# A change to a kernel

A Trainium2 kernel in raw Bass for eight cores. Each change is traced through the code before it is run; then its result is given, and at the end why.

## The inputs

From the reference program:

~~~python
D_MODEL = 1024
BATCH = 8
SEQ = 2048
DEPTH = 1
DEC_BATCH = 32
DEC_SEQ = 32
PAST_LEN = 2048
CHUNK = 64
D_MIX = D_MODEL
RET_WIDTH = D_MIX // 2
RET_HEADS = 4
RET_DK = RET_WIDTH // RET_HEADS
RET_DV = RET_WIDTH // RET_HEADS
RET_ROPE_BASE = 10000.0
ATT_WIDTH = D_MIX - RET_WIDTH
ATT_HEADS = 8
ATT_DH = ATT_WIDTH // ATT_HEADS
ATT_ROT = ATT_DH // 4
IDX_HEADS = 8
IDX_DH = 64
IDX_ROT = IDX_DH // 4
TOPK_MAX = 256
ROPE_THETA = 500000.0
Q_BLOCK = 128
D_FF = 2816
LN_EPS = 1e-5
ALPHA = (2.0 * DEPTH) ** 0.25
BETA = (8.0 * DEPTH) ** -0.25
NEG = -1e30
IN_SIZES = (RET_WIDTH, RET_WIDTH, RET_HEADS * RET_DV, RET_HEADS * RET_DV,
            ATT_WIDTH, ATT_WIDTH, ATT_WIDTH, IDX_HEADS * IDX_DH, IDX_DH, IDX_HEADS)
IN_BETA = (1.0, 1.0, BETA, 1.0, 1.0, 1.0, BETA, 1.0, 1.0, 1.0)
D_IN = sum(IN_SIZES)
F32 = jnp.float32
def setup_inputs(seed: int = 0) -> dict:
    key = jax.random.key(seed)
    ks = jax.random.split(key, 32)
    nrm = jax.random.normal
    d_in_scale = jnp.asarray(np.concatenate([np.full((s,), b, np.float32) for s, b in zip(IN_SIZES, IN_BETA)]))
    return {
        'x_prompt': nrm(ks[0], (BATCH, SEQ, D_MODEL), F32),
        'x_sample': nrm(ks[1], (DEC_BATCH, DEC_SEQ, D_MODEL), F32),
        'c_prompt': nrm(ks[2], (BATCH, D_MODEL), F32),
        'c_sample': nrm(ks[3], (DEC_BATCH, D_MODEL), F32),
        'cache_k': nrm(ks[4], (DEPTH, DEC_BATCH, PAST_LEN, ATT_HEADS, ATT_DH), F32),
        'cache_v': nrm(ks[5], (DEPTH, DEC_BATCH, PAST_LEN, ATT_HEADS, ATT_DH), F32),
        'cache_idx_k': nrm(ks[6], (DEPTH, DEC_BATCH, PAST_LEN, IDX_DH), F32),
        'state_ret': nrm(ks[7], (DEPTH, DEC_BATCH, RET_HEADS, RET_DK, RET_DV), F32),
        'w_cond': nrm(ks[8], (DEPTH, D_MODEL, 9 * D_MODEL), F32) * (0.1 * D_MODEL ** -0.5),
        'b_cond': nrm(ks[9], (DEPTH, 9 * D_MODEL), F32) * 0.01,
        'ffn1_w_gate': nrm(ks[10], (DEPTH, D_MODEL, D_FF), F32) * D_MODEL ** -0.5,
        'ffn1_w_up': nrm(ks[11], (DEPTH, D_MODEL, D_FF), F32) * D_MODEL ** -0.5,
        'ffn1_w_down': nrm(ks[12], (DEPTH, D_FF, D_MODEL), F32) * (BETA * D_FF ** -0.5),
        'ln1_g': 1.0 + 0.02 * nrm(ks[13], (DEPTH, D_MODEL), F32),
        'ln1_b': 0.02 * nrm(ks[14], (DEPTH, D_MODEL), F32),
        'w_in': nrm(ks[15], (DEPTH, D_MODEL, D_IN), F32) * (D_MODEL ** -0.5) * d_in_scale,
        'w_out': nrm(ks[16], (DEPTH, D_MIX, D_MODEL), F32) * (BETA * D_MIX ** -0.5),
        'ln2_g': 1.0 + 0.02 * nrm(ks[17], (DEPTH, D_MODEL), F32),
        'ln2_b': 0.02 * nrm(ks[18], (DEPTH, D_MODEL), F32),
        'ffn2_w_gate': nrm(ks[19], (DEPTH, D_MODEL, D_FF), F32) * D_MODEL ** -0.5,
        'ffn2_w_up': nrm(ks[20], (DEPTH, D_MODEL, D_FF), F32) * D_MODEL ** -0.5,
        'ffn2_w_down': nrm(ks[21], (DEPTH, D_FF, D_MODEL), F32) * (BETA * D_FF ** -0.5),
        'ln3_g': 1.0 + 0.02 * nrm(ks[22], (DEPTH, D_MODEL), F32),
        'ln3_b': 0.02 * nrm(ks[23], (DEPTH, D_MODEL), F32),
    }
~~~

## The kernel

This version passes the check below. Parts that the changes do not touch are left out, as marked.

~~~python
import contextlib
import itertools
import numpy as np
import concourse.bass as bass
import concourse.mybir as mybir
from concourse.bass_utils import run_bass_kernel_spmd
F32 = mybir.dt.float32
BF16 = mybir.dt.bfloat16
AF = mybir.ActivationFunctionType
ALU = mybir.AluOpType
NT = 17
D = 1024
DFF = 2816
NFC = 22
DIN = 4168
ALPHA = 2.0 ** 0.25
# ... lines 17 to 43 left out
    for kind in range(2):
# ... lines 45 to 83 left out
OUT_SHAPES = {
    "y": [NT * 128, D], "newk": [NT * 128, 512], "newv": [NT * 128, 512], "newik": [NT * 128, 64],
# ... lines 86 to 93 stand in the diff
    "p2_ld", "pa_sb", "pc_sb", "pg_ps", "pv_ps", "q_ld", "q_st", "rc_ld", "rl_r", "rl_v", "rl_x", "rp_p", "rp_v", "rr_p",
    "rr_v", "rt_a", "rt_ps", "rx_ps", "rx_sb", "s0_ld", "s0_st", "s0_v", "s0b", "s32", "sbf", "sc_ps", "sg", "silu", "sn_ld",
    "sn_st", "st0", "st1", "st2", "st3", "st_out", "stm", "th", "thr", "tp_ps", "tp_sb", "up_ps", "vaug", "vs0", "vs1",
# ... lines 97 to 102 left out
    A = {}
    for n, s in IN_SHAPES.items():
        A[n] = nc.dram_tensor(n, s, F32, kind="ExternalInput").ap()
    for n, s in CONST_SHAPES.items():
        A[n] = nc.dram_tensor("k_" + n, s, F32, kind="ExternalInput").ap()
    for n, s in OUT_SHAPES.items():
        A[n] = nc.dram_tensor(n, s, F32, kind="ExternalOutput").ap()
# ... lines 110 to 127 left out
def _emit(nc, A, es0):
    pe, act, dve, pool, sp = nc.tensor, nc.scalar, nc.vector, nc.gpsimd, nc.sync
    s = {n: es0.enter_context(nc.semaphore(n)) for n in SEM_NAMES}
    serial = itertools.count()
    def sb(es, name, shape, dt=F32):
        return es.enter_context(nc.sbuf_tensor("s%d_%s" % (next(serial), name), shape, dt))
    def ps(es, name, shape, dt=F32):
        return es.enter_context(nc.psum_tensor("p%d_%s" % (next(serial), name), shape, dt))
    identf = sb(es0, "identf", [128, 128])
    identb = sb(es0, "identb", [128, 128], BF16)
    MODT = sb(es0, "MODT", [128, 72, 5])
# ... lines 139 to 141 left out
    X2S = nc.dram_tensor("x2s_scratch", [NT * 128, D], F32).ap()
    ORS = nc.dram_tensor("ors_scratch", [NT, 128, 512], BF16).ap()
    QTS = nc.dram_tensor("qts_scratch", [NT, 128, 512], BF16).ap()
# ... lines 145 to 156 stand in the diff
        with contextlib.ExitStack() as es:
            c5 = sb(es, "c5", [5, D])
            sc = sb(es, "sc", [5, D], BF16)
            scT = sb(es, "scT", [128, 8, 5], BF16)
            bcn = sb(es, "bcn", [72, 128])
            bT = sb(es, "bT", [128, 72])
            WC = [sb(es, "WC%d" % i, [128, 8, D], BF16) for i in range(2)]
            tps = ps(es, "tps", [128, 8, 8], BF16)
            bps = ps(es, "bps", [128, 72])
# ... lines 166 to 171 left out
            def cond_pool():
                for j in range(9):
                    if j >= 2:
                        pool.wait_ge(s["c_mps"], 8 * (j - 1))
                    pool.dma_start(out=WC[j % 2][:], in_=wc_v[:, :, j * D:(j + 1) * D]).then_inc(s[wcs[j % 2]], 16)
# ... lines 177 to 198 stand in the diff
                        for kc in range(8):
                            i = pe.matmul(mps[:, j * 8 + c, :], lhsT=WC[j % 2][:, kc, c * 128:(c + 1) * 128], rhs=scT[:, kc, :],
                                          start=(kc == 0), stop=(kc == 7))
                        i.then_inc(s["c_mps"], 1)
# ... lines 203 to 209 stand in the diff
                    dve.tensor_scalar_add(out=MODT[:, j * 8:(j + 1) * 8, :], in0=MODT[:, j * 8:(j + 1) * 8, :],
                                          scalar1=1.0).then_inc(s["c_modt"], 1)
                for j in (2, 5, 8):
                    dve.tensor_scalar(out=MODT[:, j * 8:(j + 1) * 8, :], in0=MODT[:, j * 8:(j + 1) * 8, :], scalar1=1.0,
                                      scalar2={2: 0.5, 5: 1.0, 8: 0.25}[j], op0=ALU.add, op1=ALU.mult).then_inc(s["c_modt"], 1)
# ... lines 215 to 221 left out
    def post_dve(P, t, q, yps, T, st, mv):
        kind = 0 if t < 16 else 1
        if q >= 2:
            dve.wait_ge(s["x_new"], q - 1)
        for half in range(2):
# ... lines 227 to 233 left out
        for half in range(2):
# ... lines 235 to 253 left out
        sp.dma_start(out=P["LNG"][:], in_=A[lng].partition_broadcast(128)).then_inc(s["ln_ldg"], 16)
        sp.dma_start(out=P["LNB"][:], in_=A[lnb].partition_broadcast(128)).then_inc(s["ln_ldb"], 16)
    def gate_pe(k, banks, GROW, SEL):
        jg = (2, 5, 8)[k]
        for half in range(2):
# ... lines 259 to 268 left out
        for half in range(2):
# ... lines 270 to 275 left out
        P["GB"] = sb(es, "GB", [128, 2, D])
# ... lines 277 to 286 left out
            WD = sb(es, "WD", [128, NFC, D], BF16)
            WG = [sb(es, "WG%d" % i, [128, 8, 256], BF16) for i in range(2)]
            WU = [sb(es, "WU%d" % i, [128, 8, 256], BF16) for i in range(2)]
            xmT = sb(es, "xmT", [128, 8, 768], BF16)
            H = sb(es, "H", [128, NFC, 768], BF16)
# ... lines 292 to 450 left out
    def mix_stage(P, K):
        WO, kT, Vaug, ikT2, IWA = K["WO"], K["kT"], K["Vaug"], K["ikT2"], K["IW"]
        with contextlib.ExitStack() as es:
# ... lines 454 to 512 left out
            def g_done(e, name, p):
                n = gu[(name, p)]
                e.wait_ge(s[gsb[n % 2]], n // 2 + 1)
# ... lines 516 to 790 left out
            def mix_pool():
# ... lines 792 to 809 left out
                for r in range(1, NT + 2):
# ... lines 811 to 820 left out
                    if b == 8:
                        pool.wait_ge(s["s0_st"], 64)
                        pool.wait_ge(s["op_ps"], 1)
# ... lines 824 to 832 stand in the diff
                        pool.tensor_scalar(out=hve[:], in0=hmv[:, :, 1], scalar1=LN_EPS, scalar2=None, op0=ALU.add).then_inc(s["hr"], 1)
                        pool.wait_ge(s["hr"], 2 * c + 1)
                        pool.wait_ge(s["orb"], 2 * (c - 1)) if c >= 2 else None
                        pool.tensor_tensor(out=hrs[c % 2][:], in0=hve[:], in1=MHALF[:], op=ALU.pow).then_inc(s["hr"], 1)
# ... lines 837 to 933 left out
    def core_stage(P, K):
        WO, kT, Vaug, ikT2, IWA = K["WO"], K["kT"], K["Vaug"], K["ikT2"], K["IW"]
        with contextlib.ExitStack() as es:
# ... lines 937 to 943 left out
            MT = sb(es, "MT", [128, 16, 128], BF16)
# ... lines 945 to 950 left out
# ... lines 951 to 957 stand in the diff
            LN = {n: sb(es, n, [128, D]) for n in ("LNG", "LNB", "LNG3", "LNB3")}
            SR = sb(es, "SR", [128, NFC * D], BF16)
# ... lines 960 to 974 stand in the diff
            G = [ps(es, "G%d" % i, [128, 512]) for i in range(2)]
# ... lines 976 to 990 left out
# ... lines 991 to 999 stand in the diff
# ... lines 1000 to 1015 left out
            class Uses:
                def __init__(self):
# ... lines 1018 to 1033 stand in the diff
                    i = pe.transpose(Gb[u.g % 2][0:128, q, 0:src.shape[0]], src, identb[0:src.shape[0], 0:src.shape[0]])
                i.then_inc(s["gg_ps"], 1)
                u.g += 1
            def g_act(u, dst, n):
                act.wait_ge(s["gg_ps"], u.g + 1)
                act.copy(out=dst, in_=Gb[u.g % 2][:, 0:n, :] if n > 1 else Gb[u.g % 2][:, 0, :]).then_inc(s[gsb[u.g % 2]], 1)
                u.g += 1
            def g_dve(u, dst, n):
                dve.wait_ge(s["gg_ps"], u.g + 1)
                dve.tensor_copy(out=dst, in_=Gb[u.g % 2][:, 0:n, :] if n > 1 else Gb[u.g % 2][:, 0, :]).then_inc(s[gsb[u.g % 2]], 1)
                u.g += 1
# ... lines 1045 to 1202 left out
                    dve.tensor_reduce(out=BS[:, 0:1], in_=MX[p % 2][:, 0:nch], axis=mybir.AxisListType.X, op=ALU.max).then_inc(s["bq"], 1)
                    dve.tensor_reduce(out=BS[:, 1:2], in_=x[:, 0:320], axis=mybir.AxisListType.X, op=ALU.min).then_inc(s["bq"], 1)
                    dve.wait_ge(s["bq"], b + 2)
                    dve.tensor_tensor(out=BS[:, 2:3], in0=BS[:, 0:1], in1=BS[:, 1:2], op=ALU.subtract).then_inc(s["bq"], 1)
# ... lines 1207 to 1209 left out
                    dve.tensor_scalar(out=HK[:], in0=POW2[:], scalar1=BS[:, 2:3], scalar2=None, op0=ALU.mult).then_inc(s["bq"], 1)
                    dve.wait_ge(s["bq"], b + 4)
                    dve.tensor_tensor(out=BS[:, 3:4], in0=BS[:, 1:2], in1=HK[:, 0:1], op=ALU.add).then_inc(s["bq"], 1)
# ... lines 1213 to 1222 left out
                            dve.tensor_tensor(out=BS[:, 7:8], in0=BS[:, 3:4], in1=HK[:, it + 1:it + 2], op=ALU.subtract).then_inc(s["bq"], 1)
# ... lines 1224 to 1341 left out
            def s2m_act(p, u):
# ... lines 1343 to 1355 left out
                    return
# ... lines 1357 to 1366 stand in the diff
                t = SEQ[p]
                units, m0 = steps_of(t), u.m
                for step in range(len(units) + 3):
                    if step < len(units):
# ... lines 1371 to 1376 left out
                        act.activation(out=ev, in_=wv, func=AF.Exp, scale=0.125).then_inc(s["w_sb"], 1)
# ... lines 1378 to 1380 left out
                u.s2_w[p] = u.w
# ... lines 1382 to 1388 stand in the diff
                            g_dve(u, MTs[:, j0:j0 + 4, :], 4)
# ... lines 1390 to 1393 left out
                    u.mt[p] = u.g
# ... lines 1395 to 1407 stand in the diff
                    g_done(dve, n)
# ... lines 1409 to 1429 left out
                        dve.tensor_tensor(out=ev, in0=ev, in1=bc(MT[:, j:j + nk, :], 2, [128, nk, 4, 128]), op=ALU.mult).then_inc(s["mk"], 1)
# ... lines 1431 to 1522 left out
            def s2s_act(b, u):
                for n5 in range(5):
                    nk = 4 if n5 < 4 else 1
                    kv = 4 * b + n5
                    if nk == 4:
                        for k in range(4):
                            if k % 2 == 0:
                                if kv >= 2:
                                    act.wait_ge(s["w_ps"], u.kq[kv - 2])
                                g_act(u, kTs[kv % 2][:, k, :, :], 4)
                            else:
                                u.g += 1
                            yield
                    u.kq[kv if nk == 4 else -1] = u.w + 1
                    if nk == 4:
# ... lines 1538 to 1543 left out
                    act.activation(out=ev, in_=wv, func=AF.Exp, scale=0.125).then_inc(s["w_sb"], 1)
                    u.m += 1
                    u.w += 1
                    yield
                yield
                act.wait_ge(s["gg_ps"], u.g + 1)
                act.copy(out=OTs[:, :, 32 * b:32 * b + 32].rearrange("p (h i) q -> p i h q", h=2),
                         in_=Gb[u.g % 2][:, 0:2, 0:64].rearrange("p i (h q) -> p i h q", h=2)).then_inc(s[gsb[u.g % 2]], 1)
                u.g += 1
                u.ots[b] = u.g
                yield
            def s2s_dve(b, u):
# ... lines 1556 to 1563 left out
                late = None
                for n5 in range(5):
                    nk = 4 if n5 < 4 else 1
                    kv = 4 * b + n5
                    if nk == 4:
                        for k in range(4):
                            if k == 0 and late:
                                mask(*late)
                                late = None
# ... lines 1573 to 1640 left out
            def rb_pe(p, u):
# ... lines 1642 to 1656 left out
                for half in range(2):
                    g_free(u)
                    for c in range(8):
                        lhs = OR[:, c, :] if c < 4 else (OTs if p == 0 else OT)[:, c - 4, :]
# ... lines 1661 to 1666 stand in the diff
                yield
                yield
                for half in range(2):
                    pe.wait_ge(s["rl_x"], 4 * k + 4)
                    g_free(u)
                    for q in range(4):
                        kc = 4 * half + q
# ... lines 1674 to 1678 left out
                u.rb += 1
                yield
            def rb_dve(p, u):
# ... lines 1682 to 1718 stand in the diff
                u.rb += 1
                yield
            def rb_pool(p, u):
                k = u.rb
                m = mv[k % 2]
                if p:
                    u.g += 1
# ... lines 1726 to 1739 stand in the diff
                yield
# ... lines 1741 to 1757 left out
            def rb_act(p, u):
                k = u.rb
                late_act(u)
                if p:
                    if k:
                        act.wait_ge(s["gg_ps"], u.yl)
                    g_act(u, OT[:], 4)
                    u.ot[p] = u.g
# ... lines 1766 to 1776 stand in the diff
                    late_act(u)
                    if half == 0 and k:
                        act.wait_ge(s["xm_st"], 16 * k)
                    act.wait_ge(s["gg_ps"], u.g + 1)
                    for q in range(4):
                        kc = 4 * half + q
                        for (m, c0, c1) in seq_cols(SEQ[p]):
                            i = act.activation(out=XMo[:, kc, c0:c1], in_=G[u.g % 2][:, q * 128 + c0:q * 128 + c1], func=AF.Identity,
                                               scale=MODT[:, 56 + kc, m:m + 1], bias=MODT[:, 48 + kc, m:m + 1])
# ... lines 1786 to 1791 left out
            def rb_sp(p, u):
# ... lines 1793 to 1818 left out
                g_done(sp, u.g - 1)
                g_done(sp, u.g - 2)
                sp.dma_start(out=XMS[t], in_=XMo[:].rearrange("p a b -> p (a b)")).then_inc(s["xm_st"], 16)
# ... lines 1822 to 1836 stand in the diff
                return 7.0 * k[0] + 3.2 * k[1] + (19000 if k[1] > 256 else 0) + 7.6 * k[2] + 3000
            FSTEPS, done = [], 0
            for r in range(NT + 3):
# ... lines 1840 to 1842 left out
                else:
# ... lines 1844 to 1976 stand in the diff
                    pool.wait_ge(s["f_r"], 2 * q + 2)
                    pool.tensor_scalar(out=m[:, 3:4], in0=m[:, 0:1], scalar1=m[:, 2:3], scalar2=-1.0,
                                       op0=ALU.mult, op1=ALU.mult).then_inc(s["f_x"], 1)
                    pool.wait_ge(s["f_x"], 4 * q + 1)
                    pool.tensor_scalar(out=x[:], in0=x[:], scalar1=m[:, 2:3], scalar2=m[:, 3:4], op0=ALU.mult, op1=ALU.add).then_inc(s["f_x"], 1)
                    pool.wait_ge(s["f_x"], 4 * q + 2)
                    pool.tensor_tensor(out=x[:], in0=x[:], in1=LN["LNG3"][:], op=ALU.mult).then_inc(s["f_x"], 1)
                    pool.wait_ge(s["f_x"], 4 * q + 3)
                    pool.tensor_tensor(out=x[:], in0=x[:], in1=LN["LNB3"][:], op=ALU.add).then_inc(s["f_x"], 1)
                wd_v = A["f2d"].rearrange("(c p) n -> p c n", p=128)
                pool.wait_ge(s["gg_ps"], u.g)
# ... lines 1988 to 2004 stand in the diff
                    yield
            def ff_sp(u):
# ... lines 2007 to 2016 left out
                def store_y(q):
                    t = tile_of(q)
                    sp.wait_ge(s["f_x"], 4 * q + 4)
                    sp.dma_start(out=A["y"][t * 128:(t + 1) * 128, :], in_=XF[q % 2][:]).then_inc(s[fys[q % 2]], 16)
                    if q + 2 < NT:
# ... lines 2022 to 2057 stand in the diff
                for _ in range(4):
# ... lines 2059 to 2242 left out
~~~

## The check

Each version is built for the chip and then run in the instruction-level simulator with its race detector on. The run must end, and the outputs must be finite and agree with the reference within bounds. A version can fail by a data race, a semaphore race, a deadlock, NaN or inf, wrong values, a read of memory that it has not written, or a refusal by the build. The simulator fills memory that was never written with NaN and refuses most reads of bytes that still belong to an earlier tile.

## Change 1, to the kernel above

~~~diff
--- before.py
+++ after.py
@@ -86,8 +86,8 @@
     "stp": [4, 128, 128], "sts": [4, 4, 128, 128],
 }
 SEM_NAMES = (
-    "ac_ld", "bis", "bq", "c_bc", "c_bps", "c_bt", "c_c5", "c_eps", "c_idb", "c_idf", "c_ld", "c_modt", "c_mps", "c_sct",
-    "c_silu", "c_tps", "c_wc0", "c_wc1", "ci_ld0", "ci_ld1", "cn_ld", "dg_ps", "diag", "f_r", "f_v", "f_x", "fin", "fs",
+    "ac_ld", "bis", "bq", "c_bc", "c_bps", "c_c5", "c_eps", "c_idf", "c_ld", "c_modt", "c_mps", "c_act",
+    "c_tps", "c_wc0", "c_wc1", "ci_ld0", "ci_ld1", "cn_ld", "dg_ps", "diag", "f_r", "f_v", "f_x", "fin", "fs", "ge_fr0", "ge_fr1", "ge_m",
     "fs_st", "ga_sb", "gb_ps", "gb_sb", "gbl", "gbs", "gc_sb", "gg_ps", "gr_ps", "gr_sb", "gu_a", "gu_b", "h", "hn", "hr",
     "hr_c", "i_sb", "iq_ld0", "iq_ld1", "iq_st", "ks0", "ks1", "ks2", "ln_g", "ln_ldb", "ln_ldg", "ln_nm", "ln_r", "ln_v",
     "mk", "mnew", "neg", "nk_st0", "nk_st1", "nv_st", "on", "ones", "ones2", "op_ps", "or_ld", "or_st0", "or_st1", "orb",
@@ -145,12 +145,12 @@
     IQS = nc.dram_tensor("iqs_scratch", [NT, 128, 512], BF16).ap()
     XMS = nc.dram_tensor("xms_scratch", [NT, 128, D], BF16).ap()
     GBS = nc.dram_tensor("gbs_scratch", [128, D], F32).ap()
-    FGS = nc.dram_tensor("fgs_scratch", [11, 128, 4096], BF16).ap()
+    FGS = nc.dram_tensor("fgs_scratch", [22, 128, 2048], BF16).ap()
     SNS = nc.dram_tensor("sns_scratch", [128, 1160], BF16).ap()
     sp.dma_start(out=identf[:], in_=A["ident_f"]).then_inc(s["c_idf"], 16)
     sp.dma_start(out=ROWM[:], in_=A["rowm"]).then_inc(s["c_ld"], 16)
     act.wait_ge(s["c_idf"], 16)
-    act.copy(out=identb[:], in_=identf[:]).then_inc(s["c_idb"], 1)
+    act.copy(out=identb[:], in_=identf[:]).then_inc(s["c_act"], 1)
     pool.memset(mhalf[:], -0.5).then_inc(s["c_eps"], 1)
     pool.wait_ge(s["c_eps"], 1)
     def cond_stage():
@@ -177,22 +177,22 @@
                 pool.wait_ge(s["c_modt"], 7)
             def cond_act():
                 act.wait_ge(s["c_c5"], 16)
-                act.activation(out=sc[:], in_=c5[:], func=AF.Silu).then_inc(s["c_silu"], 1)
+                act.activation(out=sc[:], in_=c5[:], func=AF.Silu).then_inc(s["c_act"], 1)
                 act.wait_ge(s["c_tps"], 1)
-                act.copy(out=scT[:], in_=tps[:, :, 0:5]).then_inc(s["c_sct"], 1)
+                act.copy(out=scT[:], in_=tps[:, :, 0:5]).then_inc(s["c_act"], 1)
                 act.wait_ge(s["c_bps"], 1)
-                act.copy(out=bT[:], in_=bps[:]).then_inc(s["c_bt"], 1)
+                act.copy(out=bT[:], in_=bps[:]).then_inc(s["c_act"], 1)
                 act.wait_ge(s["c_modt"], 7)
             def cond_pe():
-                pe.wait_ge(s["c_idb"], 1)
-                pe.wait_ge(s["c_silu"], 1)
+                pe.wait_ge(s["c_act"], 1)
+                pe.wait_ge(s["c_act"], 2)
                 for kc in range(8):
                     i = pe.transpose(tps[:, kc, 0:5], sc[:, kc * 128:(kc + 1) * 128], identb[0:5, 0:5])
                 i.then_inc(s["c_tps"], 1)
                 pe.wait_ge(s["c_idf"], 16)
                 pe.wait_ge(s["c_bc"], 16)
                 pe.transpose(bps[:], bcn[:], identf[0:72, 0:72]).then_inc(s["c_bps"], 1)
-                pe.wait_ge(s["c_sct"], 1)
+                pe.wait_ge(s["c_act"], 3)
                 for j in range(9):
                     pe.wait_ge(s[wcs[j % 2]], 16 * (j // 2 + 1))
                     for c in range(8):
@@ -203,7 +203,7 @@
                 pe.wait_ge(s["c_modt"], 7)
             def cond_dve():
                 dve.wait_ge(s["c_mps"], 72)
-                dve.wait_ge(s["c_bt"], 1)
+                dve.wait_ge(s["c_act"], 4)
                 dve.tensor_tensor(out=MODT[:], in0=mps[:], in1=bc(bT[:], 2, [128, 72, 5]), op=ALU.add).then_inc(s["c_modt"], 1)
                 dve.wait_ge(s["c_modt"], 1)
                 for j in (1, 4, 7):
@@ -824,9 +824,10 @@
                         pool.dma_start(out=WO[:], in_=A["w_out"].rearrange("(kc p) n -> p kc n", p=128)).then_inc(s["wo"], 16)
                     if 2 <= b < 13:
                         for i, w in enumerate(("f2g", "f2u")):
-                            pool.dma_start(out=FGS[b - 2][:, 2048 * i:2048 * (i + 1)].rearrange("p (kc n) -> p kc n", kc=8),
-                                           in_=A[w].rearrange("(kc p) n -> p kc n", p=128)[:, :, 256 * (b - 2):256 * (b - 1)]
-                                           ).then_inc(s["fs_st"], 16)
+                            for c in range(2):
+                                pool.dma_start(out=FGS[2 * b - 4 + c][:, 1024 * i:1024 * (i + 1)].rearrange("p (kc n) -> p kc n", kc=8),
+                                               in_=A[w].rearrange("(kc p) n -> p kc n", p=128)[:, :, 256 * (b - 2) + 128 * c:256 * (b - 2) + 128 * (c + 1)]
+                                               ).then_inc(s["fs_st"], 16)
                     if 0 <= c < NT:
                         pool.wait_ge(s["hn"], 8 * c + 8)
                         pool.wait_ge(s["hr"], 2 * c) if c else None
@@ -951,7 +952,7 @@
             OT = sb(es, "OT", [128, 4, 128], BF16)
             OR = sb(es, "OR", [128, 4, 128], BF16)
             XR = sb(es, "XR", [128, D])
-            T = sb(es, "Tr", [128, 512])
+            GE = [sb(es, "GE%d" % i, [128, 512]) for i in range(2)]
             st = sb(es, "st", [128, 2, 6])
             mv = [sb(es, "mv%d" % i, [128, 5]) for i in range(2)]
             GB = sb(es, "GB", [128, 3, D])
@@ -960,15 +961,15 @@
             WD = SR[:, :].rearrange("p (c n) -> p c n", c=NFC)
             HB = sb(es, "HB", [128, NFC * 256], BF16)
             H = HB[:, :].rearrange("p (c n) -> p c n", c=NFC)
-            WGU = [sb(es, "WGU%d" % i, [128, 2, 8, 256], BF16) for i in range(2)]
-            WB = WGU[0][:].rearrange("p a b n -> p (a b n)")
+            WGU = sb(es, "WGU", [128, 3, 2, 8, 128], BF16)
+            WB = WGU[:].rearrange("p s a b n -> p (s a b n)")
             MTs = WB[:, 0:2176].rearrange("p (k n) -> p k n", n=128)
             Mnew, OTs = WB[:, 2176:2304], WB[:, 2304:2816].rearrange("p (i n) -> p i n", i=4)
             OATs = WB[0:64, 2816:3072].rearrange("p (i n) -> p i n", i=4)
             xmT = sb(es, "xmT", [128, 2, 8, 128], BF16)
             XMo = sb(es, "XMo", [128, 8, 128], BF16)
             SELc = XMo[:].rearrange("p a b -> p (a b)").bitcast(F32)[0:5, 0:256].rearrange("p (a n) -> p a n", a=2)
-            S = sb(es, "S", [128, 256])
+            S = [sb(es, "S%d" % i, [128, 256]) for i in range(2)]
             XF = [sb(es, "XF%d" % i, [128, D]) for i in range(2)]
             fst = sb(es, "fst", [128, 2, 6])
             fmv = [sb(es, "fmv%d" % i, [128, 5]) for i in range(2)]
@@ -991,9 +992,9 @@
             GROW = I[0][0:5, 0:D]
             GB1 = I[1][:, 0:D]
             iql = ("iq_ld0", "iq_ld1")
-            xfl, fys, fws, fds = ("x_ld0", "x_ld1"), ("st0", "st1"), ("st2", "st3"), ("wd0", "wd1", "wd2", "wd3")
-            X0, Y0, W0, D0 = (80, 64), (80, 64), (64, 64), 16
-            gsb, kss, vss = ("ga_sb", "gc_sb"), ("ks0", "ks1", "ks2"), ("vs0", "vs1", "vs2")
+            xfl, fys, fws, fds = ("x_ld0", "x_ld1"), ("st0", "st1"), ("st2", "st3", "x_ld2"), ("wd0", "wd1", "wd2", "wd3")
+            X0, Y0, W0, D0 = (80, 64), (80, 64), (64, 64, 64), 16
+            gsb, gef, kss, vss = ("ga_sb", "gc_sb"), ("ge_fr0", "ge_fr1"), ("ks0", "ks1", "ks2"), ("vs0", "vs1", "vs2")
             xrl, x2s = ("xr_ld0", "xr_ld1"), ("x2_st0", "x2_st1")
             def keys_of(t):
                 return 2080 if t == 16 else 128 * (t + 1)
@@ -1018,16 +1019,19 @@
                     self.g = self.w = self.v = self.m = self.passes = self.rb = 0
                     self.s1s_w, self.s2_w, self.mt, self.ot, self.y = {}, {}, {}, {}, {}
                     self.loads = None
-                    self.gu, self.fd, self.rbx, self.t_last, self.late = {}, {}, {}, None, None
+                    self.gu, self.fd, self.rbx, self.late, self.late2 = {}, {}, {}, None, []
+                    self.e = self.gm = 0
+                    self.gk, self.eu = {}, {}
                     self.ks, self.kq, self.vv, self.ots, self.rbg, self.fin = {}, {}, {}, {}, {}, {}
             def g_done(e, n):
                 e.wait_ge(s[gsb[n % 2]], n // 2 + 1)
             def g_free(u):
                 if u.g >= 2:
                     pe.wait_ge(s[gsb[u.g % 2]], u.g // 2)
-            def t_free(u):
-                if u.t_last:
-                    dve.wait_ge(s[u.t_last[0]], u.t_last[1])
+                if u.g - 2 in u.gk:
+                    pe.wait_ge(s["th"], u.gk[u.g - 2])
+            def e_done(e, n):
+                e.wait_ge(s[gef[n % 2]], n // 2 + 1)
             def g_pe(u, blocks):
                 g_free(u)
                 for q, src in enumerate(blocks):
@@ -1357,10 +1361,7 @@
                 act.wait_ge(s["mk"], u.m) if u.m else None
                 for j0 in range(0, t + 1, 4):
                     nb = min(4, t + 1 - j0)
-                    if j0 % 8:
-                        u.g += 1
-                    else:
-                        g_act(u, MT[:, j0:j0 + nb, :] if nb > 1 else MT[:, j0, :], nb)
+                    g_act(u, MT[:, j0:j0 + nb, :] if nb > 1 else MT[:, j0, :], nb)
                     yield
                 u.mt[p] = u.g
             def s2_act(p, u):
@@ -1382,7 +1383,6 @@
                 yield
             def s2m_dve(p, u):
                 t = SEQ[p]
-                late_dve(u)
                 if t == 16:
                     for j0 in range(0, 16, 4):
                         if j0 % 8:
@@ -1395,13 +1395,8 @@
                     yield
                     u.s2_w[p] = u.w
                     return
-                dve.wait_ge(s["mk"], u.m) if u.m else None
                 for j0 in range(0, t + 1, 4):
-                    nb = min(4, t + 1 - j0)
-                    if j0 % 8:
-                        g_dve(u, MT[:, j0:j0 + nb, :] if nb > 1 else MT[:, j0, :], nb)
-                    else:
-                        u.g += 1
+                    u.g += 1
                     yield
                 u.mt[p] = u.g
                 for n in range(u.mt[p] - (t + 4) // 4, u.mt[p]):
@@ -1661,6 +1656,7 @@
                         i = pe.matmul(G[u.g % 2][:, :], lhsT=lhs, rhs=WO[:, c, half * 512:(half + 1) * 512], start=(c == 0), stop=(c == 7))
                     i.then_inc(s["gg_ps"], 1)
                     u.g += 1
+                    u.e += 1
                     yield
                 u.y[p] = u.g
                 yield
@@ -1682,37 +1678,31 @@
                 k = u.rb
                 kd = 1 if p == 0 else 0
                 m = mv[k % 2]
-                late_dve(u)
                 if p:
                     u.g += 1
                     u.ot[p] = u.g
                 yield
-                dve.wait_ge(s[xrl[k % 2]], 16 * (k // 2 + 1))
+                es_ = []
                 for half in range(2):
-                    hs = slice(half * 512, (half + 1) * 512)
-                    late_dve(u)
-                    t_free(u)
-                    dve.wait_ge(s["gg_ps"], u.g + 1)
-                    dve.tensor_tensor(out=T[:], in0=G[u.g % 2][:, :], in1=GB[:, kd, hs], op=ALU.mult).then_inc(s[gsb[u.g % 2]], 1)
-                    g_done(dve, u.g)
-                    dve.scalar_tensor_tensor(out=XR[:, hs], in0=XR[:, hs], scalar=ALPHA, in1=T[:],
-                                             op0=ALU.mult, op1=ALU.add).then_inc(s["rl_v"], 1)
-                    u.t_last = ("rl_v", 5 * k + half + 1)
+                    late_dve(u, u.e - 2)
+                    u.late2.append(("rb", k, half, kd, u.g, u.e))
+                    es_.append(u.e)
                     u.g += 1
+                    u.e += 1
                     yield
                 u.y[p] = u.g
                 yield
+                late_dve(u, u.e)
                 for half in range(2):
-                    dve.wait_ge(s["rl_v"], 5 * k + 2)
+                    e_done(dve, es_[half])
                     dve.bn_stats(out=st[:, half, :], in_=XR[:, half * 512:(half + 1) * 512]).then_inc(s["rl_v"], 1)
-                dve.wait_ge(s["rl_v"], 5 * k + 4)
+                dve.wait_ge(s["rl_v"], 3 * k + 2)
                 if k >= 2:
                     dve.wait_ge(s["rl_x"], 4 * (k - 1))
                 dve.bn_aggr(out=m[:, 0:2], in_=st[:].rearrange("p a b -> p (a b)")).then_inc(s["rl_v"], 1)
                 yield
                 yield
                 for half in range(2):
-                    late_dve(u)
                     u.g += 1
                     yield
                 u.rbx[k] = u.g
@@ -1726,14 +1716,17 @@
                     u.ot[p] = u.g
                 yield
                 for half in range(2):
+                    late_pool(u)
                     u.g += 1
+                    u.e += 1
                     yield
                 u.y[p] = u.g
+                late_pool(u)
                 if k == 0:
                     pool.wait_ge(s["ln_ldg"], 48)
                     pool.wait_ge(s["ln_ldb"], 48)
                 yield
-                pool.wait_ge(s["rl_v"], 5 * k + 5)
+                pool.wait_ge(s["rl_v"], 3 * k + 3)
                 pool.tensor_scalar(out=m[:, 4:5], in0=m[:, 1:2], scalar1=LN_EPS, scalar2=None, op0=ALU.add).then_inc(s["rl_r"], 1)
                 pool.wait_ge(s["rl_r"], 2 * k + 1)
                 pool.tensor_tensor(out=m[:, 2:3], in0=m[:, 4:5], in1=MHALF, op=ALU.pow).then_inc(s["rl_r"], 1)
@@ -1766,11 +1759,14 @@
                 yield
                 for half in range(2):
                     late_act(u)
+                    u.late = ("copy", u.g, u.e, 512)
                     u.g += 1
+                    u.e += 1
                     yield
                 u.yl = u.g
                 u.y[p] = u.g
                 yield
+                late_act(u)
                 yield
                 yield
                 for half in range(2):
@@ -1822,15 +1818,16 @@
                 u.rb += 1
                 yield
             RBO = [p for r in range(NT + 3) for p in ([r - 3] if 1 <= r - 3 < NT else []) + ([0] if r - 3 == SAMPLE_RB else [])]
+            LAG = 2
             BLOCKS = [list(range(i, min(i + 2, NT))) for i in range(0, NT, 2)]
             def tile_of(q):
                 return SEQ[RBO[q]]
-            ends = list(itertools.accumulate(NFC + 4 * len(b) for b in BLOCKS))
+            ends = list(itertools.accumulate(NFC + LAG + 4 * len(b) for b in BLOCKS))
             left_in = [(SAMPLE_RB if p == 0 else p) + 3 for p in RBO]
             def most_steps(r):
                 if r <= max(left_in[0], left_in[1], SAMPLE_RB + 3):
                     return 0
-                lim = [ends[q // 2 - 1] - 9 for q in range(2, NT) if left_in[q] >= r]
+                lim = [ends[q // 2 - 1] - LAG - 9 for q in range(2, NT) if left_in[q] >= r]
                 return min(lim + [ends[-1] + 4])
             def weight(r):
                 k = [keys_of(SEQ[p]) if 0 <= p < NT else 0 for p in (r, r - 1, r - 2)]
@@ -1844,133 +1841,170 @@
                     n = 0
                 FSTEPS.append(n)
                 done += n
+            def h_done(u, j, c):
+                for par in range(2):
+                    es_ = [u.eu[(j, x)] for x in range(c + 1) if u.eu[(j, x)] % 2 == par]
+                    if es_:
+                        e_done(pe, es_[-1])
             def ff_pe(u):
                 fw = 0
                 for j, blk in enumerate(BLOCKS):
                     nt = 128 * len(blk)
                     for c in range(NFC):
-                        slot = (fw // 2) % 2
-                        if c % 2 == 0:
-                            pe.wait_ge(s[fws[slot]], W0[slot] + 16 * (fw // 4 + 1))
+                        slot = fw % 3
+                        pe.wait_ge(s[fws[slot]], W0[slot] + 16 * (fw // 3 + 1))
                         if c == 0:
                             pe.wait_ge(s["xm_ld"], 16 * (blk[-1] + 1))
                         g_free(u)
                         for part in range(2):
                             for kc in range(8):
                                 i = pe.matmul(G[u.g % 2][:, 256 * part:256 * part + nt].rearrange("p (l n) -> p l n", n=128),
-                                              lhsT=WGU[slot][:, part, kc, (c % 2) * 128:(c % 2 + 1) * 128], rhs=xmT[:, 0:len(blk), kc, :],
+                                              lhsT=WGU[:, slot, part, kc, :], rhs=xmT[:, 0:len(blk), kc, :],
                                               start=(kc == 0), stop=(kc == 7))
                         i.then_inc(s["gg_ps"], 1)
+                        fw += 1
+                        u.gk[u.g] = fw
+                        u.eu[(j, c)] = u.e
                         u.g += 1
+                        u.e += 1
                         u.gu[(j, c)] = u.g
-                        fw += 1
+                        yield
+                    for _ in range(LAG):
                         yield
                     for li, q in enumerate(blk):
-                        for half in range(2):
-                            yield
+                        for q4 in range(4):
                             g_free(u)
                             for c in range(NFC):
-                                if li == 0 and half == 0:
+                                if li == 0 and q4 == 0:
                                     if c in (0, 20, 21):
-                                        g_done(pe, u.gu[(j, max(c, 19))] - 1)
+                                        h_done(u, j, max(c, 19))
                                     if j == 0 and c in (0, 6, 12, 17):
                                         pe.wait_ge(s[fds[(0, 6, 12, 17).index(c)]], D0 + 16)
-                                i = pe.matmul(G[u.g % 2][:, :], lhsT=H[:, c, li * 128:(li + 1) * 128], rhs=WD[:, c, half * 512:(half + 1) * 512],
+                                i = pe.matmul(G[u.g % 2][:, 0:256], lhsT=H[:, c, li * 128:(li + 1) * 128], rhs=WD[:, c, q4 * 256:(q4 + 1) * 256],
                                               start=(c == 0), stop=(c == NFC - 1))
                             i.then_inc(s["gg_ps"], 1)
                             u.g += 1
-                            u.fd[(q, half)] = u.g
+                            u.e += 1
+                            u.fd[(q, q4)] = u.g
                             yield
                 for _ in range(4):
                     yield
             def late_act(u):
                 if u.late:
-                    j, c, n, nt = u.late
+                    kind, n, e, w = u.late
                     u.late = None
+                    g, o = G[n % 2], GE[e % 2]
                     act.wait_ge(s["gg_ps"], n + 1)
-                    if j + c:
-                        g_done(act, u.gu[(j, c - 1) if c else (j - 1, NFC - 1)] - 1)
-                    act.activation(out=S[:, 0:nt], in_=G[n % 2][:, 0:nt], func=AF.Tanh, scale=0.5).then_inc(s["th"], 1)
-            def late_dve(u):
-                if u.late and u.late[0] == "down":
-                    q, half, n = u.late[1:]
+                    if kind == "copy":
+                        if e >= 2:
+                            e_done(act, e - 2)
+                        act.copy(out=o[:, 0:w], in_=g[:, 0:w]).then_inc(s[gsb[n % 2]], 1)
+                    else:
+                        k = kind
+                        if k >= 2:
+                            act.wait_ge(s["fs"], 2 * (k - 1))
+                        act.activation(out=S[k % 2][:, 0:w], in_=g[:, 0:w], func=AF.Tanh, scale=0.5).then_inc(s["th"], 1)
+                        if e >= 2:
+                            e_done(act, e - 2)
+                        act.copy(out=o[:].rearrange("p (a n) -> p a n", a=2)[:, :, 0:w],
+                                 in_=g[:].rearrange("p (a n) -> p a n", a=2)[:, :, 0:w]).then_inc(s[gsb[n % 2]], 1)
+            def late_dve(u, upto):
+                while u.late2 and u.late2[0][-1] <= upto:
+                    kind, q, part, kd, n, e = u.late2.pop(0)
+                    w = 512 if kind == "rb" else 256
+                    hs = slice(part * w, (part + 1) * w)
+                    g_done(dve, n)
+                    if kind == "ff" and kd == 1:
+                        dve.wait_ge(s["gbl"], 16)
+                    dve.tensor_tensor(out=GE[e % 2][:, 0:w], in0=GE[e % 2][:, 0:w], in1=GB[:, kd, hs], op=ALU.mult).then_inc(s["ge_m"], 1)
+                    u.gm += 1
+                    dve.wait_ge(s["ge_m"], u.gm)
+                    if kind == "rb":
+                        x = XR
+                        if part == 0:
+                            dve.wait_ge(s[xrl[q % 2]], 16 * (q // 2 + 1))
+                    else:
+                        x = XF[q % 2]
+                        if part == 0:
+                            dve.wait_ge(s[xfl[q % 2]], X0[q % 2] + 16 * (q // 2 + 1))
+                    dve.scalar_tensor_tensor(out=x[:, hs], in0=x[:, hs], scalar=ALPHA, in1=GE[e % 2][:, 0:w],
+                                             op0=ALU.mult, op1=ALU.add).then_inc(s[gef[e % 2]], 1)
+            def late_pool(u):
+                if u.late:
+                    j, c, n, e, w = u.late
                     u.late = None
-                    kd = 1 if tile_of(q) == 16 else 2
-                    hs = slice(half * 512, (half + 1) * 512)
-                    dve.wait_ge(s["gg_ps"], n + 1)
-                    t_free(u)
-                    dve.tensor_tensor(out=T[:], in0=G[n % 2][:, :], in1=GB[:, kd, hs], op=ALU.mult).then_inc(s[gsb[n % 2]], 1)
-                    g_done(dve, n)
-                    if half == 0:
-                        dve.wait_ge(s[xfl[q % 2]], X0[q % 2] + 16 * (q // 2 + 1))
-                    dve.scalar_tensor_tensor(out=XF[q % 2][:, hs], in0=XF[q % 2][:, hs], scalar=ALPHA, in1=T[:],
-                                             op0=ALU.mult, op1=ALU.add).then_inc(s["f_v"], 1)
-                    u.t_last = ("f_v", 5 * q + half + 1)
-                elif u.late:
-                    j, c, n, nt = u.late
-                    u.late = None
-                    g, k = G[n % 2], NFC * j + c
+                    k, g, up = NFC * j + c, GE[e % 2][:, 0:w], GE[e % 2][:, 256:256 + w]
+                    g_done(pool, n)
+                    pool.tensor_tensor(out=up, in0=g, in1=up, op=ALU.mult).then_inc(s["fs"], 1)
+                    pool.wait_ge(s["th"], k + 1)
+                    pool.wait_ge(s["fs"], 2 * k + 1)
+                    pool.tensor_tensor(out=g, in0=S[k % 2][:, 0:w], in1=up, op=ALU.mult).then_inc(s["fs"], 1)
                     if c == 0 and j:
-                        dve.wait_ge(s["gg_ps"], u.fd[(BLOCKS[j - 1][-1], 1)])
-                    dve.wait_ge(s["th"], k + 1)
-                    dve.scalar_tensor_tensor(out=S[:, 0:nt], in0=S[:, 0:nt], scalar=1.0, in1=g[:, 0:nt],
-                                             op0=ALU.add, op1=ALU.mult).then_inc(s["fs"], 1)
-                    dve.wait_ge(s["fs"], k + 1)
-                    dve.tensor_tensor(out=H[:, c, 0:nt], in0=S[:, 0:nt], in1=g[:, 256:256 + nt], op=ALU.mult).then_inc(s[gsb[n % 2]], 1)
+                        pool.wait_ge(s["gg_ps"], u.fd[(BLOCKS[j - 1][-1], 3)])
+                    pool.wait_ge(s["fs"], 2 * k + 2)
+                    pool.tensor_tensor(out=H[:, c, 0:w], in0=g, in1=up, op=ALU.add).then_inc(s[gef[e % 2]], 1)
             def ff_act(u):
                 for j, blk in enumerate(BLOCKS):
                     nt = 128 * len(blk)
                     for c in range(NFC):
                         late_act(u)
-                        u.late = (j, c, u.g, nt)
+                        u.late = (NFC * j + c, u.g, u.e, nt)
                         u.g += 1
+                        u.e += 1
                         u.gu[(j, c)] = u.g
                         yield
+                    for _ in range(LAG):
+                        late_act(u)
+                        yield
                     for q in blk:
-                        for half in range(2):
+                        for q4 in range(4):
                             late_act(u)
+                            u.late = ("copy", u.g, u.e, 256)
+                            u.g += 1
+                            u.e += 1
                             yield
-                            u.g += 1
-                            yield
+                late_act(u)
                 for _ in range(4):
                     yield
             def ff_dve(u):
                 def stats(q):
                     for half in range(2):
-                        dve.wait_ge(s["f_v"], 5 * q + 2)
+                        e_done(dve, u.eu[(q, 2 * half)])
+                        e_done(dve, u.eu[(q, 2 * half + 1)])
                         dve.bn_stats(out=fst[:, half, :], in_=XF[q % 2][:, half * 512:(half + 1) * 512]).then_inc(s["f_v"], 1)
-                    dve.wait_ge(s["f_v"], 5 * q + 4)
+                    dve.wait_ge(s["f_v"], 3 * q + 2)
                     if q >= 2:
                         dve.wait_ge(s["f_x"], 4 * (q - 1))
                     dve.bn_aggr(out=fmv[q % 2][:, 0:2], in_=fst[:].rearrange("p a b -> p (a b)")).then_inc(s["f_v"], 1)
                 for j, blk in enumerate(BLOCKS):
-                    nt = 128 * len(blk)
                     for c in range(NFC):
-                        late_dve(u)
+                        late_dve(u, u.e - 2)
                         if j and c == 1:
                             stats(blk[0] - 1)
-                        u.late = (j, c, u.g, nt)
                         u.g += 1
+                        u.e += 1
                         u.gu[(j, c)] = u.g
                         yield
+                    for _ in range(LAG):
+                        yield
                     for li, q in enumerate(blk):
-                        for half in range(2):
-                            late_dve(u)
+                        for q4 in range(4):
+                            late_dve(u, u.e - 2)
+                            if li == 1 and q4 == 1:
+                                stats(blk[0])
+                            u.late2.append(("ff", q, q4, 1 if tile_of(q) == 16 else 2, u.g, u.e))
+                            u.eu[(q, q4)] = u.e
+                            u.g += 1
+                            u.e += 1
                             yield
-                            if li == 1 and half == 0:
-                                stats(blk[0])
-                            u.late = ("down", q, half, u.g)
-                            u.g += 1
-                            u.fd[(q, half)] = u.g
-                            yield
-                late_dve(u)
+                late_dve(u, u.e)
                 stats(NT - 1)
                 for _ in range(4):
                     yield
             def ff_pool(u):
                 def normed(q):
                     m, x = fmv[q % 2], XF[q % 2]
-                    pool.wait_ge(s["f_v"], 5 * q + 5)
+                    pool.wait_ge(s["f_v"], 3 * q + 3)
                     pool.tensor_scalar(out=m[:, 4:5], in0=m[:, 1:2], scalar1=LN_EPS, scalar2=None, op0=ALU.add).then_inc(s["f_r"], 1)
                     pool.wait_ge(s["f_r"], 2 * q + 1)
                     pool.tensor_tensor(out=m[:, 2:3], in0=m[:, 4:5], in1=MHALF, op=ALU.pow).then_inc(s["f_r"], 1)
@@ -1988,17 +2022,25 @@
                 for i, (a, b) in enumerate(((0, 6), (6, 12), (12, 17), (17, 22))):
                     pool.dma_start(out=WD[:, a:b, :], in_=wd_v[:, a:b, :]).then_inc(s[fds[i]], 16)
                 for j, blk in enumerate(BLOCKS):
+                    nt = 128 * len(blk)
                     for c in range(NFC):
+                        late_pool(u)
                         if j and c == 2:
                             normed(blk[0] - 1)
+                        u.late = (j, c, u.g, u.e, nt)
                         u.g += 1
+                        u.e += 1
+                        yield
+                    for _ in range(LAG):
+                        late_pool(u)
                         yield
                     for li, q in enumerate(blk):
-                        for half in range(2):
-                            yield
-                            if li == 1 and half == 0:
+                        for q4 in range(4):
+                            if li == 1 and q4 == 2:
                                 normed(blk[0])
                             u.g += 1
+                            u.e += 1
+                            u.fd[(q, q4)] = u.g
                             yield
                 normed(NT - 1)
                 for _ in range(4):
@@ -2022,36 +2064,36 @@
                         sp.wait_ge(s[fys[q % 2]], Y0[q % 2] + 16 * (q // 2 + 1))
                         load_x(q + 2)
                 def load_w(n):
-                    if n >= 2:
-                        j, c = (n - 2) // 11, 2 * ((n - 2) % 11) + 1
-                        sp.wait_ge(s["gg_ps"], u.gu[(j, c)])
-                    if n < 11 * len(BLOCKS):
-                        sp.dma_start(out=WGU[n % 2][:].rearrange("p a b n -> p (a b n)"), in_=FGS[n % 11]).then_inc(s[fws[n % 2]], 16)
+                    if n >= 3:
+                        sp.wait_ge(s["gg_ps"], u.gu[((n - 3) // NFC, (n - 3) % NFC)])
+                    if n < NFC * len(BLOCKS):
+                        sp.dma_start(out=WGU[:, n % 3, :, :, :].rearrange("p a b n -> p (a b n)"), in_=FGS[n % NFC]).then_inc(s[fws[n % 3]], 16)
                 sp.wait_ge(s["gg_ps"], u.g)
-                sp.wait_ge(s["rl_v"], 5 * u.rb)
-                sp.wait_ge(s["fs_st"], 16 * 22)
+                sp.wait_ge(s["rl_v"], 3 * u.rb)
+                sp.wait_ge(s["fs_st"], 16 * 44)
                 sp.dma_start(out=GB[:, 1, :], in_=GBS[:, :]).then_inc(s["gbl"], 16)
                 load_m(0)
                 load_w(0)
                 load_w(1)
+                load_w(2)
                 load_x(0)
                 load_x(1)
                 for j, blk in enumerate(BLOCKS):
                     for c in range(NFC):
+                        if j and c == 1:
+                            store_y(blk[0] - 2)
                         if j and c == 5:
                             store_y(blk[0] - 1)
                         u.g += 1
                         u.gu[(j, c)] = u.g
-                        if c % 2 and 11 * j + c // 2 + 2 < 11 * len(BLOCKS):
-                            load_w(11 * j + c // 2 + 2)
+                        load_w(NFC * j + c + 3)
                         yield
                     if j + 1 < len(BLOCKS):
                         load_m(j + 1)
+                    for _ in range(LAG):
+                        yield
                     for li, q in enumerate(blk):
-                        for half in range(2):
-                            yield
-                            if li == 1 and half == 1:
-                                store_y(blk[0])
+                        for q4 in range(4):
                             u.g += 1
                             yield
                 store_y(NT - 1)
~~~

### Trace

1. The diff, hunk by hunk.
 - Semaphores: `c_bt`, `c_idb`, `c_sct`, `c_silu` give way to `c_act`. `ge_fr0`, `ge_fr1`, `ge_m` are added, so the count is unchanged.
 - `FGS` becomes `[22, 128, 2048]`, and its mix-stage fill is split into 128-column chunks.
 - `T` becomes `GE[2]`, `S` becomes two tiles, and `WGU` becomes one tile of three slots under the alias `WB`.
 - `x_ld2` becomes a weight semaphore, and `Uses` gains `e`, `gm`, `gk`, `eu`, `late2`.
 - `s2m` evacuates every `MT` bank on ScalarE.
 - `rb_*`: ScalarE copies G to GE and VectorE finishes from GE. `rl_v` goes from 5 to 3 increments per tile.
 - `ff_*`: tanh and copy on ScalarE, the gate product on GpSimd, the down projection in quarters, a `LAG` of 2, and new store and load steps.

2. `c_act`. ScalarE increments it for identb (1), Silu (2), scT (3) and bT (4). The waits are 1, 2, 3 and 4. One engine increments in strict FIFO order, so each value names one instruction. Closed.

3. `FGS`. For b = 2..12 and c = 0, 1, the index `2 * b - 4 + c` covers 0..21. Each (i, c) writes 1024 elements as kc = 8 by n = 128, in columns `256 * (b - 2) + 128 * c`. There are 11*2*2 = 44 DMAs, and SP waits for `16 * 44`. The load puts gate then up into `[2, 8, 128]`, which matches `WGU[:, slot, part, kc, :]`. Closed.

4. Space per partition. `T` to `GE` adds 2048 bytes, `S` adds 1024, and `WGU` falls from 16384 to 12288. The net is -1024. `WB` needs 3072 elements of 6144. `OTs` and `OATs` now lie in slot 1 as well, but all three `load_w` calls follow `sp.wait_ge(s["gg_ps"], u.g)`, after the sample's tile has left. Closed.

5. Is W0 = 64 right for `x_ld2`? The bases (80, 64) for `x_ld0`, `x_ld1` and (80, 64, 64, 64) for `st0..st3` match 17 tiles over four slots: 5, 4, 4, 4 loads or stores. That makes `x_ld2` 64. Its earlier increments are left out, so this is consistent rather than proved. Chunk n waits `64 + 16 * (n // 3 + 1)` in slot n % 3. The reload of n waits for `gu` of n - 3, set just before at step c. First trip: n = 3 after c = 0. Last: n ≥ 198 only waits.

6. G release. Use n gets one `gsb` increment, now from the ScalarE copy. PE, before n + 2, waits for it, and for `th >= gk` because tanh also reads the bank. `gk` holds fw after its increment, which is k + 1. In `late_pool` GpSimd reads only GE and S and writes GE and H, all SBUF, so the PSUM ban in the Trainium skill is respected. Closed.

7. GE release. The copy for e waits for `gef` of e - 2. The finisher is GpSimd for up chunks and VectorE for the rest. Can increments from two engines satisfy the wrong wait? Finisher e needs copy e, which waits for finisher e - 2 on the same parity, so each parity's increments are in a chain. Closed.

8. Gate arithmetic. up = g*up (`fs` 2k+1), g = S*up (`fs` 2k+2), H = g + up = (tanh + 1)*g*up, the old product. S[k % 2] is rewritten after `fs >= 2 * (k - 1)`, exactly k - 2's second increment. For k = 0 the kind is the integer 0, not "copy", and the tuple is truthy. With nt = 128 in the last block, the copy moves two runs of 128 to offsets 0 and 256, the ones GpSimd reads. H at c = 0 of block j waits for `fd[(last, 3)]`.

9. Down projection. `h_done` waits for both parities up to c = 19, then 20 and 21. GpSimd flushes chunk 21 in the first LAG step, so no cycle forms. Every `ff_*` yields 22 + 2 + 4 per tile, equal to `ends`. `late_dve(u, u.e - 2)` at the second tile's q4 = 1 has flushed the first tile's four quarters before `stats(blk[0])`. At c = 1 of the next block all of the second tile's are flushed.

10. `stats` and `normed`. Each q gives f_v 3 increments: waits 3q+2 and 3q+3 fit. The old first wait also covered the previous `bn_aggr` before `fst` is overwritten. Now later VectorE instructions, whose completion is waited through `gef`, stand between them on a FIFO engine. The same holds for `st` in `rb_dve`. Whether the detector takes a later completion as covering the earlier read cannot be read off these lines.

11. `GB[:, 1]`. SP overwrites it after `rl_v >= 3 * u.rb`. Each tile's statistics follow `e_done` on its residual sums, so its gain reads are over. The reader waits `gbl >= 16`, which is exact if the load is the semaphore's only user; none other is printed. Closed.

12. SP order. `store_y(blk[0] - 2)` at c = 1 and `blk[0] - 1` at c = 5 cover 0..15 and `store_y(NT - 1)` covers 16. `load_x(q + 2)` follows each store with `q + 2 < NT`. The step limit subtracts LAG because `load_m` precedes the LAG yields. Closed.

13. `s2m`. ScalarE takes all (t+4)//4 banks after the `mk` wait, and VectorE advances `u.g` equally and then runs its loop over the same uses. The removed `late_dve` calls no longer release a bank, so PE does not need them.

14. Deferred copies in `rb_act`. After half 1, use n waits in `u.late` through two yields before `late_act`. Could another generator make ScalarE wait on n + 2 first? PE cannot start n + 2 until n is copied, so this would deadlock. FF steps and later rb halves call `late_act` first. `s2s_act` does not: it calls `g_act` directly on even k. If its steps ran between those yields and claimed n + 2 on ScalarE, the queue would stop. FF itself never meets `s2s`, since `most_steps` returns 0 until `SAMPLE_RB + 3`. The merging driver and the value of `SAMPLE_RB` are left out, so the overlap of `rb` with `s2s` stays open.

15. Weighing. The printed counts, slots and shapes agree. The riskiest new access is PE reusing G after the deferred ScalarE copy. `g_free`, with its `gsb` and `th` waits, orders the memory, and the `late_act` calls keep it moving among rb and FF steps. The remaining danger is the deadlock of step 14, possible only under an unseen interleaving. Behind it come the bases of `x_ld2` and the `fst` reuse. The forecast is a narrow pass.

Verdict before the run: it passes the check (chance of passing: 56 in 100).

### Result

The version failed with a data race.

~~~text
RaceCondition: Single-core race (core 0)
READ(s78_hmv) without proper synchronization with prior op WRITE(s78_hmv) which is DVE instruction #329, but this READ is only synchronized with DVE instructions through #318.
Prior Instruction I-9187 : DVE BNStatsAggregate out=[dt.float32@s78_hmv_set:[[8, 128], [1, 2]]] in=[dt.float32@s77_hst_set:[[24, 128], [1, 6]]]  update:S[hn]++1
Current Instruction I-9997 :  PL TensorScalarPtr out=[dt.float32@s79_hve_set:[[4, 128], [1, 4]]] in=[dt.float32@s78_hmv_set+1:[[8, 128], [2, 4]], 0.00001] op0=AluOpType.add reverse0=False op1=AluOpType.bypass reverse1=False apply_transpose=False is_tensor_scalar_addr=False is_scalar_tensor_tensor=False is_tensor_tensor_scan=False negate_second_output=False  update:S[hr]++1
~~~

## Trying a fix

The message names a Pool read of `s78_hmv` whose producer is VectorE #329, while Pool is synchronized only through #318. The read is `pool.tensor_scalar(out=hve[:], in0=hmv[:, :, 1]...`, guarded by `pool.wait_ge(s["hn"], 8 * c + 8)`. Change 1 puts `for c in range(2):` just above it, in the `2 <= b < 13` branch. Python keeps the last loop value, so `c` is 1 afterwards and the guard asks for 16 whichever tile is due. Later statistics need a higher count, so Pool passes early. The same 1 spoils the `hr` waits, skips the `orb` wait and always picks `hrs[1]`. Step 3 checked the indices but not this reuse. The repair must leave the tile's `c` intact: a separate name for the chunk keeps the new `FGS` layout. No other printed new loop overwrites a name needed after it.

~~~diff
--- before.py
+++ after.py
@@ -825,7 +825,7 @@
                     if 2 <= b < 13:
                         for i, w in enumerate(("f2g", "f2u")):
-                            for c in range(2):
-                                pool.dma_start(out=FGS[2 * b - 4 + c][:, 1024 * i:1024 * (i + 1)].rearrange("p (kc n) -> p kc n", kc=8),
-                                               in_=A[w].rearrange("(kc p) n -> p kc n", p=128)[:, :, 256 * (b - 2) + 128 * c:256 * (b - 2) + 128 * (c + 1)]
+                            for fc in range(2):
+                                pool.dma_start(out=FGS[2 * b - 4 + fc][:, 1024 * i:1024 * (i + 1)].rearrange("p (kc n) -> p kc n", kc=8),
+                                               in_=A[w].rearrange("(kc p) n -> p kc n", p=128)[:, :, 256 * (b - 2) + 128 * fc:256 * (b - 2) + 128 * (fc + 1)]
                                                ).then_inc(s["fs_st"], 16)
                     if 0 <= c < NT:
~~~

With `fc` for the chunk, `c` again names the tile, and the `hn`, `hr` and `orb` waits and the `hrs` slot are those of the version that passed. The 44 transfers and the 22 chunk indices stay as they are, and no space or semaphore count changes. The risk lies in what the early race hid: the interleaving of the deferred ScalarE copies with `s2s_act`, the base of `x_ld2`, and the reuse of `fst`. A pass is somewhat likelier than a failure. Chance of passing: 68 in 100.

The patched version deadlocked.

~~~text
DeadlockException: Deadlock detected!
simulate(): machine quiescent with 5 timeline(s) still parked — deadlock:
  Core 0: PE waits for ACT, ACT waits for PE.
  Core 0: PE is stuck at I-13074 (EventSemaphore, just before kernel.py:1038): ga_sb (Sem129) is 43 and must be >= 44. ACT I-23059 (TensorCopy, kernel.py:1043) would add 1, but comes 1 instruction after I-23058, where ACT is stuck; 196 more instructions would add to it.
  Core 0: ACT is stuck at I-23058 (EventSemaphore, just before kernel.py:1043): gg_ps (Sem135) is 88 and must be >= 89. PE I-13078 (Matmult, kernel.py:1038) would add 1, but comes 4 instructions after I-13074, where PE is stuck; 390 more instructions would add to it.
[cut]
~~~

### A second try, on top of the first

The run shows the first fault gone: the race on `s78_hmv` no longer appears, and a deadlock that it hid does, the hazard of step 14. The message is cut. PE needs `ga_sb` at 44, so it is in `g_free` for use 88 and lacks the release of use 86. ScalarE is in `g_act` at `gg_ps` 89, so it waits for use 88 itself. The copy of 86 is thus likely the one that `rb_act` left in `u.late`; `g_act` never flushes it, and between the yields it lies behind that wait in ScalarE's queue. The repair must place each bank's copy before any ScalarE wait on a later use. `rb_act` can issue it in its own step, as VectorE did before. `g_act` should flush too, in case a copy is still pending there.

~~~diff
--- before.py
+++ after.py
@@ -1040,4 +1040,5 @@
                 u.g += 1
             def g_act(u, dst, n):
+                late_act(u)
                 act.wait_ge(s["gg_ps"], u.g + 1)
                 act.copy(out=dst, in_=Gb[u.g % 2][:, 0:n, :] if n > 1 else Gb[u.g % 2][:, 0, :]).then_inc(s[gsb[u.g % 2]], 1)
@@ -1761,4 +1762,5 @@
                     late_act(u)
                     u.late = ("copy", u.g, u.e, 512)
+                    late_act(u)
                     u.g += 1
                     u.e += 1
~~~

Use n is now released before ScalarE can reach a wait for n + 2. The added `e_done` wait closes no cycle: VectorE flushes up to `u.e - 2` and GpSimd its pending chunk in the same step, both from earlier copies. No count or space changes, since each copy is only issued earlier. What may still show is a left-out reader of `rl_v` or `f_v` with the old stride, the base of `x_ld2`, or a race in the feed-forward part that neither run reached. Chance of passing: 70 in 100.

The patched version passed the check.

The pass confirms both repairs together: the race and the deadlock are gone in the simulator; the patched version was not run on a chip. It cures both faults and gives up the deferral of the `rb_act` copies, so ScalarE now waits there for PE's projection. Neither hunk of the second try was tested alone, and its attribution to `rb_act` leans on the left-out driver. The first try's "always picks `hrs[1]`" holds only for `2 <= b < 13`.

## Why change 1 failed

Two rules decide the case. The first is Python scoping: a loop variable keeps its last value, and `if 0 <= c < NT:` with the lines after it reads `c` as the tile index. Before the change the fill loop ran over `i, w` only and left `c` intact. By the Trainium skill's account engines synchronize only through semaphores, so a wait whose count stops at tile 1 orders no later aggregate. A chip would be harmed: the wait does not cover the producer, and `hrs` goes to the wrong slot (not run).

The second is queue order. ScalarE's queue is strict FIFO by the Trainium skill, so a bank's release must be issued before any ScalarE wait for work that PE does after claiming that bank again. Before the change `rb_dve` released the bank in the same step, on VectorE, so no ScalarE wait could stand in front of it.

The trace in hindsight. Step 3 checked `for c in range(2):` only for DMA indices and counts ("the index `2 * b - 4 + c` covers 0..21") and closed. Its 44 DMAs and their layout are right, but it assumed the new name was free. The very next printed lines, `if 0 <= c < NT:` and `8 * c + 8`, read `c`. Setting c = 1 there gives `hn` >= 16 at every b from 2 to 12, which shows the race before any run.

Step 14 named the right hazard, and the second run bore it out: ScalarE stopped in `g_act` with a release outstanding. It left open whether the steps overlap, since the merging driver is left out. The printed code already showed that `g_act` flushes nothing while `rb_act` keeps a copy across yields, so correctness hung on an order that the change did not enforce. That called for a lower forecast.

Step 10's doubt about `fst` and step 5's about `x_ld2` did not show: the patched version passed with both as they were. Step 15 said the printed counts and slots agree; the `hn` wait and the slot of `hrs` do not. It also named the deadlock as the remaining danger, while a wait in the printed lines of `mix_pool` was already wrong.

To carry over. When a change adds a Python loop to code that emits instructions, check whether its variable is already live and read after the loop, in wait values and buffer indices above all. When it defers a release on an engine, check that the release is issued before any wait of that engine for work that needs it.
